# A change to a kernel

A Trainium2 kernel in raw Bass for eight cores. Each change is traced through the code before it is run; then its result is given, and at the end why.

## The inputs

From the reference program:

~~~python
D_MODEL = 2048
BATCH = 8
SEQ = 2048
DEPTH = 1
HEAD_DIM = 64
MIX_WIDTH = D_MODEL
DIFF_WIDTH = MIX_WIDTH // 2
DIFF_HEADS = DIFF_WIDTH // (2 * HEAD_DIM)
SWA_WIDTH = MIX_WIDTH - DIFF_WIDTH
SWA_Q_HEADS = SWA_WIDTH // HEAD_DIM
SWA_KV_HEADS = SWA_Q_HEADS // 4
SWA_GROUP = SWA_Q_HEADS // SWA_KV_HEADS
WINDOW = 128
Q_BLOCK = 128
D_FF = -(-8 * D_MODEL // (3 * 256)) * 256
RMS_EPS = 1e-5
DIFF_Q_COLS = DIFF_HEADS * 2 * HEAD_DIM
DIFF_K_COLS = DIFF_HEADS * 2 * HEAD_DIM
DIFF_V_COLS = DIFF_HEADS * 2 * HEAD_DIM
SWA_Q_COLS = SWA_Q_HEADS * HEAD_DIM
SWA_K_COLS = SWA_KV_HEADS * HEAD_DIM
SWA_V_COLS = SWA_KV_HEADS * HEAD_DIM
IN_COLS = DIFF_Q_COLS + DIFF_K_COLS + DIFF_V_COLS + SWA_Q_COLS + SWA_K_COLS + SWA_V_COLS
def setup_inputs(seed: int = 0) -> dict:
    key = jax.random.key(seed)
    ks = jax.random.split(key, 16)
    f32 = jnp.float32
    nrm = lambda k, shape, s: jax.random.normal(k, shape, f32) * s
    return {
        "x": nrm(ks[0], (BATCH, SEQ, D_MODEL), 1.0),
        "attn_norm_w": 1.0 + nrm(ks[1], (DEPTH, D_MODEL), 0.02),
        "w_in": nrm(ks[2], (DEPTH, D_MODEL, IN_COLS), D_MODEL ** -0.5),
        "lambda_q1": nrm(ks[3], (DEPTH, HEAD_DIM), 0.1),
        "lambda_k1": nrm(ks[4], (DEPTH, HEAD_DIM), 0.1),
        "lambda_q2": nrm(ks[5], (DEPTH, HEAD_DIM), 0.1),
        "lambda_k2": nrm(ks[6], (DEPTH, HEAD_DIM), 0.1),
        "subln_w": 1.0 + nrm(ks[7], (DEPTH, 2 * HEAD_DIM), 0.02),
        "sinks": nrm(ks[8], (DEPTH, SWA_Q_HEADS), 0.5),
        "w_out": nrm(ks[9], (DEPTH, MIX_WIDTH, D_MODEL), MIX_WIDTH ** -0.5),
        "ffn_norm_w": 1.0 + nrm(ks[10], (DEPTH, D_MODEL), 0.02),
        "w_gate": nrm(ks[11], (DEPTH, D_MODEL, D_FF), D_MODEL ** -0.5),
        "w_up": nrm(ks[12], (DEPTH, D_MODEL, D_FF), D_MODEL ** -0.5),
        "w_down": nrm(ks[13], (DEPTH, D_FF, D_MODEL), D_FF ** -0.5),
        "final_norm_w": 1.0 + nrm(ks[14], (D_MODEL,), 0.02),
    }
~~~

## The kernel

This version passes the check below. Parts that the changes do not touch are left out, as marked.

~~~python
import math
from dataclasses import dataclass, field
import numpy as np
import concourse.bass as bass
import concourse.mybir as mybir
from concourse.bass_utils import run_bass_kernel_spmd
F32 = mybir.dt.float32
BF16 = mybir.dt.bfloat16
AF = mybir.ActivationFunctionType
ALU = mybir.AluOpType
AX = mybir.AxisListType
S = 2048
D = 2048
NK = 16
GT = 512
EPS = 1e-5
LAMBDA_INIT = 0.8 - 0.6 * math.exp(-0.3 * 0)
SLOPE_D = [2.0 ** (-8.0 * (h + 1) / 8) for h in range(8)]
SLOPE_S = [2.0 ** (-8.0 * (h + 1) / 16) for h in range(16)]
NSLOT = 5
NOBF = 3
XAHEAD = 4
LAG = 2
THIRDS = [(0, 15), (15, 30), (30, 44)]
SPANS = [(t, 0, GT) for _ in range(2) for t in range(4)] + [(0, 0, GT), (1, 0, GT), (2, 0, GT),
                                                           (3, 0, 256), (3, 256, 384), (3, 384, GT)]
NSPAN = len(SPANS)
UNITS = ([("d", h) for h in range(7, 1, -1)] + [("w", c, i) for c in range(2) for i in range(4)]
         + [("d", 1), ("d", 0)])
KBUF = [0, 1, 0, 1, 0, 1] + [0] * 4 + [1] * 4 + [0, 1]
VBUF = [0, 0, 1, 1, 0, 0] + [1] * 8 + [0, 0]
VSET = {4: 2, 6: 4, 14: 3}
def heads_of(u):
    return [u[1], u[1]] if u[0] == "d" else [8 * u[1] + u[2], 8 * u[1] + 4 + u[2]]
def chunk_of(u):
    return u[1] if u[0] == "d" else 8 + 4 * u[1] + u[2]
def qk_columns():
    cols = [np.arange(128) + h * 128 for h in range(8)]
    cols += [np.arange(128) + 1024 + h * 128 for h in range(8)]
    for c in range(2):
        for i in range(4):
            a, b = 8 * c + i, 8 * c + 4 + i
            cols.append(np.concatenate([np.arange(64) + 3072 + a * 64, np.arange(64) + 3072 + b * 64]))
    cols += [np.arange(128) + 4096 + c * 128 for c in range(2)]
    return cols
def v_columns():
    cols = [np.concatenate([np.arange(128) + 2048 + h * 128 for h in (a, a - 1)]) for a in (7, 5, 3, 1)]
    return cols + [np.arange(256) + 4352]
def out_rows():
    rows = [np.arange(1024)]
    for c in range(2):
        for i in range(4):
            for hd in (8 * c + i, 8 * c + 4 + i):
                rows.append(1024 + hd * 64 + np.arange(64))
    return np.concatenate(rows)
@dataclass
class Dense:
    kind: str
    a: int
    tg: int
    pieces: list
    unit: int = 0
    count: int = 16
    cost: float = 1.0
    first: bool = False
    k0: int = 0
    bank: int = 0
    cols: tuple = (0, GT)
    sid: int = -1
    seq: int = 0
@dataclass
class Item:
    job: int
    mms: list
    exps: list
    blocks: list
    masks: list
    first: bool = False
    last: bool = False
BIAS_G = [(h, dd) for h in range(7, 1, -1) for dd in range(-3, 13)]
BIAS_D = [(0, h, d) for h in (1, 0) for d in range(5)] + [(1, h, d) for h in range(16) for d in range(2)]
BIAS_AT = {("g",) + b: n for n, b in enumerate(BIAS_G)}
BIAS_AT.update({b: len(BIAS_G) + n for n, b in enumerate(BIAS_D)})
NBIAS = len(BIAS_AT)
def far(h, d):
    return d > 0 and SLOPE_D[h] * (128 * (d - 1) + 1) > 124.0
def items_of(u, g, job):
    T0 = 4 * g
    out = []
    if u[0] == "d" and u[1] >= 2:
        h = u[1]
        for kt in range(T0):
            nq = sum(not far(h, T0 + j - kt) for j in range(4))
            if nq:
                b = BIAS_AT["g", h, T0 - kt]
                out.append(Item(job, [(kt, 0, nq, 0)], [(0, nq * 128, (b, b))],
                                [(kt, q, q * 128) for q in range(nq)], []))
        b = [BIAS_AT["g", h, -j] for j in range(4)]
        out.append(Item(job, [(T0, 0, 4, 0)], [(0, 512, (b[0], b[0]))],
                        [(T0, q, q * 128) for q in range(4)], [(0, 1, "C")]))
        out.append(Item(job, [(T0 + 1, 1, 3, 0), (T0 + 3, 3, 1, 384)],
                        [(0, 384, (b[1], b[1])), (384, 128, (b[3], b[3]))],
                        [(T0 + 1, q, (q - 1) * 128) for q in (1, 2, 3)] + [(T0 + 3, 3, 384)],
                        [(0, 1, "C"), (384, 1, "C")]))
        out.append(Item(job, [(T0 + 2, 2, 2, 0)], [(0, 256, (b[2], b[2]))],
                        [(T0 + 2, q, (q - 2) * 128) for q in (2, 3)], [(0, 1, "C")]))
    else:
        hd = heads_of(u)
        ds = range(2) if u[0] == "w" else [d for d in range(16) if not far(u[1], d)]
        for d in ds:
            qs = [q for q in range(4) if T0 + q - d >= 0]
            if not qs:
                continue
            b = tuple(BIAS_AT[int(u[0] == "w"), x, d] for x in hd)
            mask = [(qs[0] * 128, len(qs), "C")] if d == 0 else [(qs[0] * 128, len(qs), "P")] if u[0] == "w" else []
            out.append(Item(job, [(T0 + q - d, q, 1, q * 128) for q in qs], [(qs[0] * 128, len(qs) * 128, b)],
                            [(T0 + q - d, q, q * 128) for q in qs], mask))
    out[0].first = True
    out[-1].last = True
    return out
class Plan:
    def __init__(self):
        self.steps = []
        self.groups = []
        self.items = []
        self.jobs = []
        self.pieces = []
        self.piece_last = []
        self.slot = []
        self.slot_turn = []
        self.empty = {"q": 0, "k": 0, "v": 0, "x2": 0, "g": 0, "u": 0}
        self.banks = list(range(8))
        self.turn = 0
        self.rest = []
        self.done = 0
        self.build()
    def step(self, *s):
        self.steps.append(s)
    def bank(self):
        b = self.banks[self.turn % len(self.banks)]
        self.turn += 1
        return b
    def piece(self, *p):
        self.pieces.append(p)
        self.piece_last.append(-1)
        r = len(self.pieces) - 1
        slot = r if r <= NSLOT else (r - 1) % NSLOT
        self.slot.append(slot)
        self.slot_turn.append(self.slot[:r].count(slot) + 1)
        return r
    def follower(self, r):
        return None if r == NSLOT else r + NSLOT + (1 if r < NSLOT else 0)
    def begin(self, grp):
        n = len(self.groups)
        self.groups.append(grp)
        grp.bank = self.bank()
        grp.first = any(self.piece_last[r] < 0 for r in grp.pieces)
        kind = {"o": "x2", "d": "x2"}.get(grp.kind, grp.kind)
        self.empty[kind] += 1
        grp.seq = self.empty[kind]
        for r in grp.pieces:
            self.piece_last[r] = n
        return n
    def projections(self, units):
        out = []
        for n in units:
            u = UNITS[n]
            first_of_c = u[0] == "w" and u[2] == 0
            qrow = u[1] if u[0] == "d" else 16 + 4 * u[1] + u[2]
            r = self.piece("wi", qrow)
            out += [Dense("q", qrow, tg, [r], n) for tg in range(4)]
            if u[0] == "d" or first_of_c:
                krow = 8 + u[1] if u[0] == "d" else 24 + u[1]
                r = self.piece("wi", krow)
                out += [Dense("k", krow, tg, [r], n) for tg in range(4)]
            if n in VSET:
                rs = [self.piece("wv", VSET[n], half) for half in range(2)]
                out += [Dense("v", VSET[n], tt, rs, n, count=32, cost=0.5) for tt in range(8)]
        return out
    def whole(self, grp, empty=True):
        n = self.begin(grp)
        self.step("mm", n, 0, grp.count)
        if empty:
            self.step("ev", n)
        self.release(n)
        return n
    def release(self, n):
        for r in self.groups[n].pieces:
            if r in self.final and self.final[r] == id(self.groups[n]):
                if self.follower(r) is not None:
                    self.step("ld", self.follower(r))
    def stretch(self, groups):
        assert not self.rest
        self.rest = groups
        for grp in groups:
            for r in grp.pieces:
                self.final[r] = id(grp)
    def fill(self, cost):
        self.owed += cost
        while self.rest and self.owed >= 0.5:
            grp = self.rest[0]
            if self.done == 0:
                self.current = self.begin(grp)
            k = min(grp.count - self.done, max(1, int(self.owed / grp.cost + 0.5)))
            self.step("mm", self.current, self.done, self.done + k)
            self.owed -= k * grp.cost
            self.done += k
            if self.done == grp.count:
                self.rest.pop(0)
                self.done = 0
                self.step("ev", self.current)
                self.release(self.current)
                self.after_group()
    def after_group(self):
        for f in self.hooks:
            f()
    def flush(self):
        self.fill(1e6)
        self.owed = 0.0
    def run_jobs(self, jobs, reserve):
        lists = []
        for (n, g) in jobs:
            j = len(self.jobs)
            its = items_of(UNITS[n], g, j)
            first = len(self.items) + sum(len(x) for x in lists)
            lists.append(its)
            self.jobs.append((n, g, first, first + len(its) - 1))
        total = sum(len(x) for x in lists)
        work = sum((grp.count - (self.done if i == 0 else 0)) * grp.cost for i, grp in enumerate(self.rest))
        each = max(0.0, work - reserve * len(jobs)) / total
        boundary = min(reserve, work / len(jobs))
        for its in lists:
            for it in its:
                self.items.append(it)
                i = len(self.items) - 1
                self.step("qk", i)
                if i >= 1 and self.items[i - 1].masks:
                    self.step("mk", i - 1)
                self.fill(each / 2)
                self.later()
                if i >= LAG:
                    self.pv(i - LAG, boundary)
                self.fill(each / 2)
                self.rest_of_output()
    def pv(self, i, boundary):
        if self.items[i].first:
            self.fill(boundary)
        self.step("pv", i)
        if self.items[i].last:
            j = self.items[i].job
            self.step("f1", j)
            self.half_done.append(j)
            self.due.append([1, j])
    def rest_of_output(self):
        while self.half_done:
            self.step("f1b", self.half_done.pop(0))
    def later(self):
        for d in list(self.due):
            d[0] -= 1
            if d[0] < 0:
                self.due.remove(d)
                self.step("f2", d[1])
                self.step("tr", d[1])
    def drain(self, last_masks=True):
        n = len(self.items)
        if self.items[n - 1].masks:
            self.step("mk", n - 1)
        for i in range(n - LAG, n):
            self.fill(3)
            self.later()
            self.pv(i, 6)
            self.fill(3)
            self.rest_of_output()
        for _ in range(3):
            self.fill(3)
            self.later()
    def build(self):
        self.final = {}
        self.owed = 0.0
        self.due = []
        self.hooks = []
        self.half_done = []
        self.opening()
        self.banks, self.turn = [0, 1], 0
        nu = len(UNITS)
        for s in range(nu - 2):
            self.stretch(self.projections([s + 1]))
            self.run_jobs([(s, g) for g in range(4)], 12 if UNITS[s][0] == "d" else 6)
            self.flush()
        p = self.projections([nu - 1])
        self.stretch([p[4 * (i % 2) + i // 2] for i in range(8)])
        kept = self.rest[-2:]
        self.rest = self.rest[:-2]
        self.run_jobs([(nu - 2, g) for g in range(4)] + [(nu - 1, 0), (nu - 1, 1)], 6)
        self.flush()
        self.rest = kept
        self.run_jobs([(nu - 1, 2)], 12)
        self.flush()
        self.outproj_a(nu)
        self.outproj_b()
        self.ffn(0)
        self.ffn(1)
    def opening(self):
        q, k = self.piece("wi", UNITS[0][1]), self.piece("wi", 8 + UNITS[0][1])
        v = [[self.piece("wv", a, half) for half in range(2)] for a in range(2)]
        for r in range(NSLOT + 1):
            self.step("ld", r)
        waiting = []
        for tg in range(4):
            gq, gk = Dense("q", UNITS[0][1], tg, [q]), Dense("k", 8 + UNITS[0][1], tg, [k])
            gv = [Dense("v", a, 2 * tg + i, v[a], 2 * a, count=32, cost=0.5) for a in range(2) for i in range(2)]
            if tg == 3:
                for grp in (gq, gk, gv[1], gv[3]):
                    for r in grp.pieces:
                        self.final[r] = id(grp)
            self.step("x", tg, 0)
            if tg:
                self.step("rb", tg - 1)
            for n in waiting[:2]:
                self.step("ev", n)
            self.step("x", tg, 1)
            for n in waiting[2:]:
                self.step("ev", n)
            waiting = [self.begin(gq), self.begin(gk)]
            for i in range(NK):
                for n in waiting:
                    self.step("mm", n, i, i + 1)
            for n in waiting:
                self.release(n)
            waiting.append(self.whole(gv[0], False))
            self.step("S", tg, self.bank())
            waiting.append(self.whole(gv[1], False))
            self.step("B", tg, self.bank())
            waiting += [self.whole(x, False) for x in gv[2:]]
        self.step("rb", 3)
        for n in waiting:
            self.step("ev", n)
    def outproj_a(self, nu):
        self.step("xa", 0)
        while self.due:
            self.later()
        for d in range(1, XAHEAD):
            self.step("xa", d)
        groups = []
        for d in range(NK):
            r = self.piece("wo", d)
            groups += [Dense("o", d, tg, [r], sid=4 + tg) for tg in range(2)]
        groups[:6] = groups[0:6:2] + groups[1:6:2]
        for grp in groups:
            for r in grp.pieces:
                self.final[r] = id(grp)
        self.hooks = [self.square_last, self.next_x]
        self.sums = []
        self.rest = groups[:12]
        self.run_jobs([(nu - 1, 3)], 12)
        self.drain()
        self.flush()
        self.banks = list(range(8))
        self.step("wide")
        self.rest = groups[12:]
        for _ in range(3):
            self.fill(8)
            self.later()
        self.flush()
        self.step("xb")
        self.sums_out()
        self.hooks = []
        assert not self.due
    def next_x(self):
        grp = self.groups[-1]
        if grp.tg == 1 and grp.a + XAHEAD < NK:
            self.step("xa", grp.a + XAHEAD)
    def square_last(self):
        grp = self.groups[-1]
        self.step("sq", grp.sid, grp.a)
        self.sums_out()
        if grp.a:
            self.sums.append((grp.sid, grp.a))
    def sums_out(self):
        while self.sums:
            self.step("ac", *self.sums.pop(0))
    def outproj_b(self):
        groups = []
        for d in range(NK):
            r = self.piece("wo", d)
            groups += [Dense("o", d, tg, [r], sid=4 + tg) for tg in (2, 3)]
        self.stretch(groups)
        h2 = [(tg, k) for tg in (0, 1) for k in range(NK)]
        for n in range(32):
            self.fill(16)
            self.square_last()
            if n in (1, 2):
                self.step("S", 4 + n - 1, self.bank())
            if n in (3, 4):
                self.step("B", 4 + n - 3, self.bank())
            for _ in range(2):
                if n >= 4 and h2 and (h2[0][0] == 0 or n >= 5):
                    self.step("h2", *h2.pop(0))
            if n >= 3:
                self.step("xl", n + 5)
        self.sums_out()
        assert not h2
    def ffn(self, half):
        tgs = (2 * half, 2 * half + 1)
        n = 0
        h2 = [(tg, k) for k in range(NK) for tg in (2, 3)] if half == 0 else []
        fo = [(8 + tg, d) for d in range(NK) for tg in (0, 1)] if half == 1 else []
        sid = 6 if half == 0 else 8
        for j in range(3):
            if half == 0:
                self.step("rl", j)
        count = 0
        for t, (f0, f1) in enumerate(THIRDS):
            for f in range(f0, f1):
                for kind in ("g", "u"):
                    r = self.piece("w" + kind, f)
                    self.final[r] = 0
                    pair = [Dense(kind, f, tg, [r]) for tg in tgs]
                    self.final[r] = id(pair[1])
                    for grp in pair:
                        self.whole(grp)
                        count += 1
                        if count in (2, 3):
                            self.step("S", sid + count - 2, self.bank())
                        if count in (5, 6):
                            self.step("B", sid + count - 5, self.bank())
                        if count > 6 and h2:
                            self.step("h2", *h2.pop(0))
                            if len(h2) >= 3:
                                self.step("rl", 32 - len(h2) + 2)
                        if count > 6 and fo:
                            self.step("fo", *fo.pop(0))
                            if len(fo) % 2 == 0:
                                self.step("xr", 15 - len(fo) // 2)
                if half == 1 and t == 2 and f % 2:
                    self.step("lw", (f - f0) // 2)
            self.sums = []
            if half == 1 and t == 2:
                self.last_third()
                break
            for d in range(NK):
                r = self.piece("wd", d, t)
                pair = [Dense("d", d, tg, [r], count=f1 - f0, k0=t, sid=8 + tg) for tg in tgs]
                self.final[r] = id(pair[1])
                for grp in pair:
                    self.whole(grp)
                    if t == 2:
                        self.square_last()
            self.sums_out()
    def last_third(self):
        for d in range(7, NK):
            self.step("lw", d)
        fo = []
        for sid in range(10, NSPAN):
            tg, c0, c1 = SPANS[sid]
            for d in range(NK):
                self.whole(Dense("d", d, tg, [], count=14, k0=2, cols=(c0, c1), sid=sid))
                self.square_last()
                if sid > 10 and d == 1:
                    self.step("S", sid - 1, self.bank())
                if sid > 10 and d == 3:
                    self.step("B", sid - 1, self.bank())
                    fo += [(sid - 1, x) for x in range(NK)]
                if fo:
                    self.step("fo", *fo.pop(0))
                if fo and sid == 12:
                    self.step("fo", *fo.pop(0))
            self.sums_out()
        for f in fo:
            self.step("fo", *f)
        self.step("S", NSPAN - 1, self.bank())
        self.step("B", NSPAN - 1, self.bank())
        for d in range(NK):
            self.step("fo", NSPAN - 1, d)
def build_nc():
    nc = bass.Bass("TRN2", target_bir_lowering=False)
    PE, ACT, DVE, POOL, SP = nc.tensor, nc.scalar, nc.vector, nc.gpsimd, nc.sync
    plan = Plan()
    steps, groups, items, jobs, pieces = plan.steps, plan.groups, plan.items, plan.jobs, plan.pieces
    def din(name, shape):
        return nc.dram_tensor(name, shape, F32, kind="ExternalInput").ap()
    xT = din("xT", [D, S])
    wi = din("wi", [26, 128, 2048])
    wv = din("wv", [5, 2, 128, 2048])
    wo = din("wo", [16, 128, 2048])
    wg = din("wg", [44, 128, 2048])
    wu = din("wu", [44, 128, 2048])
    wd = din("wd", [16, 128, 44 * 128])
    params = din("params", [128, 448])
    out = nc.dram_tensor("out", [D, S], F32, kind="ExternalOutput").ap()
    x2s = nc.dram_tensor("x2s", [32, 128, GT], F32, kind="Internal").ap()
    out_k = out.rearrange("(k p) n -> p k n", p=128)
    xT_k = xT.rearrange("(k p) n -> p k n", p=128)
    base = 16512
    at_a, at_b = base, base + 65536
    at_c = at_b + 65536
    at_e = at_c + 46592
    at_d = at_e + 8192
    at_f = at_d + NSLOT * 4096
    def at(name, shape, dt, offset):
        return nc.alloc_sbuf_tensor_at(name, shape, dt, offset=offset)
    hT = at("hT", [128, NK, S], BF16, at_a)
    X2 = at("X2", [128, NK, 1024], F32, at_a)
    stage = [at(f"stage{i}", [128, NK, GT], F32, at_b + i * 32768) for i in range(2)]
    OB = at("OB", [128, NK, S], BF16, at_b)
    Qb = [at(f"Q{i}", [128, S], BF16, at_c + i * 4096) for i in range(2)]
    Kb = [at(f"K{i}", [128, S], BF16, at_c + 8192 + i * 4096) for i in range(2)]
    Vd = [at(f"Vd{i}", [128, 16, 2, 130], BF16, at_c + 16384 + i * 8448) for i in range(2)]
    Vs = at("Vs", [128, 16, 4, 66], BF16, at_c + 16384 + 8448)
    pT = at("pT", [128, 3, 2, GT], BF16, at_c + 33280)
    ost = at("ost", [128, 4, 128], F32, at_c + 39424)
    sqo = at("sqo", [128, 4, 128], F32, at_c + 41472)
    obf = at("obf", [128, NOBF, 4, 128], BF16, at_c + 43520)
    sq_in = at("sq_in", [128, 3, GT], F32, at_c + 33280)
    acc_in = [at(f"acc_in{i}", [128, GT], F32, at_c + 39424 + i * 2048) for i in range(2)]
    sqr = at("sqr", [128, 2, GT], F32, at_c)
    sg = at("sg", [128, 2, GT], F32, at_c + 4096)
    act = at("act", [128, 15, 1024], BF16, at_c + 8192)
    XS = at("XS", [128, 8, GT], F32, at_c + 16384)
    RS = at("RS", [128, 3, GT], F32, at_c + 39424)
    rbc = at("rbc", [128, 4, GT], F32, at_e)
    wr = at("wr", [128, NSLOT, 2048], BF16, at_d)
    wx = at("wx", [128, 2048], BF16, at_c + 4096)
    place = {"at": at_f}
    def const(name, shape, dt):
        n = 2 if dt == BF16 else 4
        for q in shape[1:]:
            n *= q
        t = at(name, shape, dt, place["at"])
        place["at"] += (n + 31) // 32 * 32
        return t
    ident = const("ident", [128, 128], BF16)
    identf = const("identf", [128, 128], F32)
    maskC = const("maskC", [128, 128], BF16)
    maskP = const("maskP", [128, 128], BF16)
    Tg = const("Tg", [128, 16], F32)
    Td = const("Td", [128, 5], F32)
    bias = const("bias", [128, NBIAS], F32)
    par = const("par", [128, 448], F32)
    sinkp = const("sinkp", [128, 16], F32)
    nw = par[:, 0:48].rearrange("p (a k) -> p a k", a=3)
    sinkbc = par[:, 48:64]
    sublnbc = par[:, 64:192]
    lam4 = par[:, 192:448].rearrange("p (a e) -> p a e", a=4)
    ones = const("ones", [128, 4], F32)
    nh = const("nh", [128, 4], F32)
    lsm = const("lsm", [128, 8], F32)
    nlam = const("nlam", [128, 1], F32)
    vv = const("vv", [128, NSPAN, 4], F32)
    rst = const("rst", [128, NSPAN, 4], F32)
    rr = const("rr", [128, 2, 4], F32)
    rn = const("rn", [128, 4], F32)
    ssq = const("ssq", [128, 4], F32)
    vq = const("vq", [128, 4], F32)
    rq = const("rq", [128, 4], F32)
    den = const("den", [128, 2, 4], F32)
    rden = const("rden", [128, 2, 4], F32)
    assert place["at"] <= 16481 + 212863, place["at"]
    ps = nc.alloc_psum_tensor("ps", [128, 8, GT], F32)
    def sem(name):
        return nc.alloc_semaphore(name)
    s_set_pool, s_set_dve, s_set_act = sem("s_set_pool"), sem("s_set_dve"), sem("s_set_act")
    s_par = sem("s_par")
    s_x = [[sem(f"s_x{i}{q}") for q in range(4)] for i in range(2)]
    s_w = [sem(f"s_w{i}") for i in range(NSLOT + 1)]
    s_wl = [sem(f"s_wl{d}") for d in range(NK)]
    s_xa = [sem(f"s_xa{d}") for d in range(NK)]
    s_xl = [sem(f"s_xl{i}") for i in range(8)]
    s_xt = [sem(f"s_xt{i}") for i in range(8)]
    s_rl = [sem(f"s_rl{i}") for i in range(3)]
    s_st = [sem(f"s_st{d}") for d in range(NK)]
    s_sl = sem("s_sl")
    s_dg = sem("s_dg")
    s_qk = sem("s_qk")
    s_pv = sem("s_pv")
# ... lines 576 to 600 left out
    for it in items:
        e = []
        for m in range(2):
            ne += len(it.exps)
            e.append(ne)
        exp_end.append(e)
        nm += 1 if it.masks else 0
        mk_end.append(nm)
    for j, (n, g, a, b) in enumerate(jobs):
        if UNITS[n][0] == "d":
# ... lines 611 to 615 left out
    for s in steps:
        if s[0] == "ev":
            grp = groups[s[1]]
            kind = {"k": "q", "d": "o"}.get(grp.kind, grp.kind)
            seq[kind] += 1
            grp.seq = seq[kind]
            if kind == "q":
                qk_ready[grp.kind, grp.a, grp.tg] = grp.seq
            if grp.kind == "o" or grp.kind == "d" and grp.k0 == 2:
                x2_at[grp.sid, grp.a] = grp.seq
            if kind == "v":
# ... lines 627 to 631 left out
    def q_row(u):
        return u[1] if u[0] == "d" else 16 + 4 * u[1] + u[2]
    def k_row(u):
        return 8 + u[1] if u[0] == "d" else 24 + u[1]
    def v_set(u):
        return (7 - u[1]) // 2 if u[0] == "d" else 4
    def v_block(n, kt, m):
        u = UNITS[n]
        if u[0] == "d":
            return Vd[VBUF[n]][:, kt, 1 - u[1] % 2, :]
        return Vs[:, kt, 2 * u[1] + m, :]
    def pv_place(n, m, q):
        if UNITS[n][0] == "w":
            return 5 + m, q * 66
        return (5 + m, q * 130) if q < 3 else (7, m * 130)
    def tile_of(tg, d, c0=0, c1=GT):
        return X2[:, d, tg % 2 * GT + c0:tg % 2 * GT + c1]
    def acc_of(sid):
        tg, c0, c1 = SPANS[sid]
        return acc_in[tg % 2][:] if sid < 4 else rbc[:, 2 + tg % 2, c0:c1]
    def rbc_of(sid):
        tg, c0, c1 = SPANS[sid]
        return rbc[:, tg if sid < 4 else tg % 2, c0:c1]
    def kept(d, f):
        return OB[:, d % 8 * 2 + f // 7, d // 8 * 1024 + f % 7 * 128:d // 8 * 1024 + (f % 7 + 1) * 128]
    def score_bank(i, m):
        return 2 + (2 * i + m) % 3
    def slot(r):
        s = plan.slot[r]
        return wr[:, s, :] if s < NSLOT else wx[:]
    def turned(j):
        return s_tr[j % NOBF], 64 * (j // NOBF + 1)
    def pe_program():
        freed = [None] * 8
        st = {"x2": 0, "glu": 0, "third": -1}
        def take(b, sem_, value):
            if freed[b] is not None:
                PE.wait_ge(*freed[b])
            freed[b] = (sem_, value)
        def inputs(n, grp, i):
            if grp.kind == "q" and grp.unit == 0:
                PE.wait_ge(s_hT, grp.tg * 16 + i + 1)
            if grp.kind == "o" and i == 0 and grp.a == 0:
                last_j = len(jobs) - 4 + grp.tg
                for j in range(last_j - NOBF + 1, last_j + 1):
                    PE.wait_ge(*turned(j))
            if grp.kind == "g" and i == 0 and grp.a == 0:
                PE.wait_ge(s_h2, 16 * (grp.tg + 1) if grp.tg < 2 else 64)
            if grp.kind == "d" and i == 0 and st["third"] != (grp.tg // 2, grp.k0):
                PE.wait_ge(s_glu, st["glu"] - 2)
            if grp.kind == "d" and i == grp.count - 1 and st["third"] != (grp.tg // 2, grp.k0):
                PE.wait_ge(s_glu, st["glu"])
                st["third"] = (grp.tg // 2, grp.k0)
        def dense(n, a, b):
            grp = groups[n]
            if a == 0:
                take(grp.bank, n_sum[grp.kind], grp.seq)
                if not grp.pieces and grp.sid == 10:
                    PE.wait_ge(s_wl[grp.a], 32)
                if grp.first:
                    for r in grp.pieces:
                        PE.wait_ge(s_w[plan.slot[r]], 16 * plan.slot_turn[r])
            for i in range(a, b):
# ... lines 695 to 702 left out
                else:
# ... lines 704 to 706 left out
                    ins = PE.matmul(out=ps[:, grp.bank, c0:c1],
                                    lhsT=w[:, i * 128:(i + 1) * 128] if grp.pieces else kept(grp.a, i),
                                    rhs=rhs[:, i, c + c0:c + c1], start=(i == 0), stop=(i == grp.count - 1))
                if i == grp.count - 1:
                    ins.then_inc(s_dg, 1)
            if grp.kind == "u" and b == grp.count:
                st["glu"] += 1
        def scores(i):
# ... lines 715 to 733 left out
        def values(i):
# ... lines 735 to 737 left out
            if it.first:
# ... lines 739 to 744 left out
                st["opened"] = set()
                if u[0] == "w" and jobs[it.job - 1][0] != n and UNITS[n - 1][0] == "d":
                    PE.wait_ge(s_von, 3)
            if it.masks:
# ... lines 749 to 760 left out
        def sums(sid, b):
            acc = acc_of(sid)
            n = (SPANS[sid][2] - SPANS[sid][1]) // 128
            take(b, s_v, sid + 1)
            PE.wait_ge(s_ac, ac_done[sid])
            for j in range(n):
                ins = PE.matmul(out=ps[:, b, j:j + 1], lhsT=acc[:, j * 128:(j + 1) * 128], rhs=ones[:, 0:1],
                                start=(j == 0), stop=True, skip_group_check=True)
            ins.then_inc(s_S, 1)
        def spread(sid, b):
            take(b, s_rb, sid + 1)
            PE.wait_ge(s_rs, sid + 1)
            for j in range((SPANS[sid][2] - SPANS[sid][1]) // 128):
                ins = PE.matmul(out=ps[:, b, j * 128:(j + 1) * 128],
                                lhsT=rst[:, sid, j:j + 1].broadcast_to([128, 128]), rhs=identf[:],
                                start=(j == 0), stop=True, skip_group_check=True)
            ins.then_inc(s_B, 1)
# ... lines 778 to 795 left out
    def act_program():
        st = {"ring": 0}
        b_at = {}
        def exps(i):
            it = items[i]
            if i == 0:
                ACT.wait_ge(s_ac, 60)
            if i >= 3:
                ACT.wait_ge(s_pv, i - 2)
            for m in range(2):
                ACT.wait_ge(s_qk, 2 * i + m + 1)
                for (col, nc_, b) in it.exps:
                    ACT.activation(out=pT[:, i % 3, m, col:col + nc_], in_=ps[:, score_bank(i, m), col:col + nc_],
                                   func=AF.Exp, scale=0.125, bias=bias[:, b[m]:b[m] + 1]).then_inc(s_exp, 1)
        def square(sid, k, src):
            if k == 0:
                if sid >= 2:
                    ACT.wait_ge(s_S, min(sid - 1, 10))
                dst = acc_of(sid)
            else:
# ... lines 816 to 822 left out
        def empty(n):
            grp = groups[n]
            if grp.kind == "v":
                ACT.wait_ge(s_dg, n + 1)
# ... lines 827 to 843 left out
        def rstd_out(sid):
            ACT.wait_ge(s_B, sid + 1)
            if sid in (4, 5):
                ACT.wait_ge(s_qke, 104)
            elif sid in (6, 7):
                ACT.wait_ge(s_h2, 32)
            elif sid in (8, 9):
                ACT.wait_ge(s_h2, 64)
            elif sid >= 10:
                ACT.wait_ge(s_fo, 32)
            ACT.activation(out=rbc_of(sid), in_=ps[:, b_at[sid], 0:SPANS[sid][2] - SPANS[sid][1]],
                           func=AF.Copy).then_inc(s_rb, 1)
        def constants():
            ACT.wait_ge(s_set_dve, 4)
            ACT.activation(out=lsm[:, 2:4], in_=lsm[:, 0:2], func=AF.Exp).then_inc(s_set_act, 1)
            ACT.wait_ge(s_set_pool, 12)
            for h in range(16):
                ACT.activation(out=sinkp[:, h:h + 1], in_=Td[:, 0:1], func=AF.Exp, scale=SLOPE_S[h],
                               bias=sinkbc[:, h:h + 1]).then_inc(s_set_act, 1)
# ... lines 863 to 885 left out
    def dve_program():
        st = {"sq": 0, "ac": 0, "dch": 0, "h2": 0, "x2": {}}
        sq_at = {}
        def chained(ins):
            ins.then_inc(s_dch, 1)
            st["dch"] += 1
        def add_square(sid, k):
            DVE.wait_ge(s_sq, sq_at[sid, k])
            if st["ac"]:
                DVE.wait_ge(s_ac, st["ac"])
            r = st["ac"]
            acc = acc_of(sid)
            src = sq_in[:, r % 3, :] if sid < 4 else sqr[:, r % 2, SPANS[sid][1]:SPANS[sid][2]]
            st["ac"] += 1
            DVE.tensor_tensor(out=acc, in0=acc, in1=src, op=ALU.add).then_inc(s_ac, 1)
        def prepare(tg, half):
# ... lines 902 to 910 left out
            if half:
                for k in range(7, NK):
                    add_square(tg, k)
        def empty(n):
            grp = groups[n]
            if grp.kind in ("v", "g"):
                return
# ... lines 918 to 934 left out
            else:
                if grp.kind == "o" and grp.tg >= 2:
                    j = 2 * grp.a + grp.tg - 2
                    DVE.wait_ge(s_xl[j % 8], 16 * (j // 8 + 1))
# ... lines 939 to 984 left out
        def head_squares(j):
            DVE.wait_ge(s_fr, j + 1)
            chained(DVE.tensor_tensor(out=sqo[:], in0=ost[:], in1=ost[:], op=ALU.mult))
            DVE.wait_ge(s_dch, st["dch"])
            chained(DVE.tensor_reduce(out=ssq[:], in_=sqo[:], axis=AX.X, op=ALU.add))
            DVE.wait_ge(s_dch, st["dch"])
            DVE.tensor_scalar(out=vq[:], in0=ssq[:], scalar1=1.0 / 128, scalar2=EPS, op0=ALU.mult,
                              op1=ALU.add).then_inc(s_vq, 1)
# ... lines 993 to 1007 left out
        def normalised(j):
            DVE.wait_ge(s_rq, diff_seq[j])
            if j >= NOBF:
                DVE.wait_ge(*turned(j - NOBF))
            for q in range(4):
                ins = DVE.scalar_tensor_tensor(out=obf[:, j % NOBF, q, :], in0=ost[:, q, :], scalar=rq[:, q:q + 1],
                                               in1=sublnbc, op0=ALU.mult, op1=ALU.mult)
            ins.then_inc(s_obf, 1)
# ... lines 1016 to 1029 left out
        def final(sid, d):
            tg, c0, c1 = SPANS[sid]
            if d == 0:
                DVE.wait_ge(s_rb, sid + 1)
            DVE.wait_ge(s_x2, x2_at[sid, d])
            dst = tile_of(tg, d, c0, c1)
            DVE.scalar_tensor_tensor(out=dst, in0=dst, scalar=nw[:, 2, d:d + 1], in1=rbc_of(sid),
                                     op0=ALU.mult, op1=ALU.mult).then_inc(s_fo, 1)
# ... lines 1038 to 1103 left out
    def pool_program():
        st = {"set": 0}
        def made(ins):
            ins.then_inc(s_set_pool, 1)
            st["set"] += 1
        def selected(tile, op, fill, base_, pattern, cm):
            POOL.wait_ge(s_set_pool, st["set"])
            made(POOL.affine_select(out=tile[:], in_=tile[:], compare_op=op, fill=fill, base=base_, pattern=pattern,
                                    channel_multiplier=cm))
        def source(name, a, *more):
            if name == "wi":
                return wi[a], 2048
            if name == "wv":
                return wv[a, more[0]], 2048
            if name == "wd":
                f0, f1 = THIRDS[more[0]]
                return wd[a][:, f0 * 128:f1 * 128], (f1 - f0) * 128
            return {"wo": wo, "wg": wg, "wu": wu}[name][a], 2048
        def load(r):
            if r >= len(pieces):
                return
            if r > NSLOT:
                POOL.wait_ge(s_dg, plan.piece_last[before[r]] + 1)
            src, n = source(*pieces[r])
            POOL.dma_start(out=slot(r)[:, 0:n], in_=src).then_inc(s_w[plan.slot[r]], 16)
        def load_kept(d):
            if d == 0:
                POOL.wait_ge(s_dg, last_in[0] + 1)
            if d == 8:
                POOL.wait_ge(s_dg, last_in[1] + 1)
            for h in range(2):
                f0 = (THIRDS[2][0] + 7 * h) * 128
                c = d // 8 * 1024
                POOL.dma_start(out=OB[:, d % 8 * 2 + h, c:c + 896], in_=wd[d][:, f0:f0 + 896]).then_inc(s_wl[d], 16)
        before = {plan.follower(r): r for r in range(len(pieces))}
        last_in = [max(n for n, grp in enumerate(groups) if grp.kind == "u" and grp.tg // 2 == h) for h in range(2)]
        load(0)
        load(1)
# ... lines 1142 to 1161 left out
        last3 = max(b for (n, g, a, b) in jobs if n == 3)
        first4 = min(j for j, (n, g, a, b) in enumerate(jobs) if n == 4)
        for s in steps:
            if s[0] == "ld" and s[1] > NSLOT:
                load(s[1])
            elif s[0] == "S":
# ... lines 1168 to 1181 left out
    def sp_program():
        st = {"fo": 0, "sq": 64}
        sq_at = {}
        def x_load(tg):
            if tg == 1:
                SP.wait_ge(s_w[3], 16)
            if tg >= 2:
                SP.wait_ge(s_hT, 16 * (tg - 1))
                SP.wait_ge(s_sq, 16 * (tg - 1))
            for q in range(4):
                SP.dma_start(out=stage[tg % 2][:, 4 * q:4 * q + 4, :],
                             in_=xT_k[:, 4 * q:4 * q + 4, tg * GT:(tg + 1) * GT]).then_inc(s_x[tg % 2][q], 16)
        def second_half_x(j):
            d, tg = j // 2, 2 + j % 2
            if j >= 8:
                SP.wait_ge(s_xt[j % 8], 16 * (j // 8))
                SP.wait_ge(s_sq, sq_at[(j - 8) // 2, 2 + j % 2])
            SP.dma_start(out=XS[:, j % 8, :],
                         in_=xT[d * 128:(d + 1) * 128, tg * GT:(tg + 1) * GT]).then_inc(s_xl[j % 8], 16)
        SP.dma_start(out=par[:], in_=params).then_inc(s_par, 16)
        x_load(0)
        for tg in range(1, 4):
            x_load(tg)
        for s in steps:
            if s[0] == "xa":
                d = s[1]
                if d == 0:
# ... lines 1209 to 1256 left out
            elif s[0] == "xr":
                d = s[1]
                SP.wait_ge(s_st[d], 32)
                SP.dma_start(out=X2[:, d, :].rearrange("p (t n) -> p t n", t=2),
                             in_=x2s[2 * d:2 * d + 2].rearrange("j p n -> p j n")).then_inc(s_xa[d], 16)
        for d in range(NK):
            SP.wait_ge(s_st[d], 32)
        SP.wait_ge(s_sl, 16 * (16 * (NSPAN - 12) + 4 * 2))
# ... lines 1265 to 1270 left out
_NC_CACHE = {}
def kernel(x, attn_norm_w, w_in, lambda_q1, lambda_k1, lambda_q2, lambda_k2, subln_w, sinks, w_out,
# ... lines 1273 to 1276 left out
    def by_column(w, cols):
        return w[:, cols].reshape(-1, 128, len(cols)).transpose(1, 0, 2).reshape(128, -1)
# ... lines 1279 to 1281 left out
    shared = {
# ... lines 1283 to 1288 left out
        "params": f(np.concatenate([w.reshape(16, 128).T for w in norms] + [np.tile(v, (128, 1)) for v in small], axis=1)),
# ... lines 1290 to 1297 left out
~~~

## The check

Each version is built for the chip and then run in the instruction-level simulator with its race detector on. The run must end, and the outputs must be finite and agree with the reference within bounds. A version can fail by a data race, a semaphore race, a deadlock, NaN or inf, wrong values, a read of memory that it has not written, or a refusal by the build. The simulator fills memory that was never written with NaN and refuses most reads of bytes that still belong to an earlier tile. The race detector takes semaphore waits and drains, with what follows from them, as order. Queue order serves between TensorE's matmuls and transposes, except in the row-tile case below; on another engine it does not order a compute instruction's write after an earlier compute instruction's read, whatever the distance. It also counts as data races, when nothing orders them, two engines on one PSUM bank and 32-partition quadrant, reads included; two matmuls from different row tiles of one tiling mode into one bank and quadrant; and two Pool instructions in which different Q7 cores both read or both write the same 16 partitions, the cores being counted from each operand's start partition. A wait on an engine's compute instruction covers its earlier compute instructions. Most reads of SBUF or PSUM bytes last written under another tensor's name are refused, padding included.

## Change 1, to the kernel above

~~~diff
--- before.py
+++ after.py
@@ -289,14 +289,10 @@
             self.flush()
         p = self.projections([nu - 1])
         self.stretch([p[4 * (i % 2) + i // 2] for i in range(8)])
-        kept = self.rest[-2:]
-        self.rest = self.rest[:-2]
+        kept = self.rest.pop()
         self.run_jobs([(nu - 2, g) for g in range(4)] + [(nu - 1, 0), (nu - 1, 1)], 6)
         self.flush()
-        self.rest = kept
-        self.run_jobs([(nu - 1, 2)], 12)
-        self.flush()
-        self.outproj_a(nu)
+        self.outproj_a(nu, kept)
         self.outproj_b()
         self.ffn(0)
         self.ffn(1)
@@ -335,12 +331,7 @@
         self.step("rb", 3)
         for n in waiting:
             self.step("ev", n)
-    def outproj_a(self, nu):
-        self.step("xa", 0)
-        while self.due:
-            self.later()
-        for d in range(1, XAHEAD):
-            self.step("xa", d)
+    def outproj_a(self, nu, kept):
         groups = []
         for d in range(NK):
             r = self.piece("wo", d)
@@ -351,7 +342,10 @@
                 self.final[r] = id(grp)
         self.hooks = [self.square_last, self.next_x]
         self.sums = []
-        self.rest = groups[:12]
+        self.asked = 0
+        self.rest = [kept] + groups[:3]
+        self.run_jobs([(nu - 1, 2)], 12)
+        self.rest += groups[3:12]
         self.run_jobs([(nu - 1, 3)], 12)
         self.drain()
         self.flush()
@@ -368,10 +362,14 @@
         assert not self.due
     def next_x(self):
         grp = self.groups[-1]
-        if grp.tg == 1 and grp.a + XAHEAD < NK:
-            self.step("xa", grp.a + XAHEAD)
+        want = 2 if grp.kind == "k" else grp.a + 3 if grp.tg == 0 else grp.a + 1 + XAHEAD
+        while self.asked < min(want, NK):
+            self.step("xa", self.asked)
+            self.asked += 1
     def square_last(self):
         grp = self.groups[-1]
+        if grp.sid < 0:
+            return
         self.step("sq", grp.sid, grp.a)
         self.sums_out()
         if grp.a:
~~~

### Trace

1. Hunks in order.
 - build: `kept = self.rest.pop()` holds back only the K projection of span 3 of unit 15. The separate `run_jobs([(nu - 1, 2)], 12)` and its flush leave build, and `kept` goes to outproj_a.
 - outproj_a, head: `xa 0`, `while self.due: self.later()` and `xa 1..3` go. These touched X2 (same bytes as hT), s_xa and the f2/tr steps.
 - outproj_a, body: `self.asked = 0`, rest is `[kept] + groups[:3]` during job (15,2), then `groups[3:12]` is added for job (15,3).
 - next_x: asks for xa steps by a count `want`.
 - square_last: returns when `grp.sid < 0`.

2. Projection order. `p[4 * (i % 2) + i // 2]` gives q0,k0,q1,k1,q2,k2,q3,k3, so `pop()` takes k3. Job (15,2) reads K and Q up to span 2. q3 and k3 are needed only by job (15,3). k3 heads the rest list, so it precedes that job. Closed.

3. Do the xa loads overwrite hT while k3 still reads it? X2[:, d] and hT[:, d] are the same 4096 bytes. After k3, `want = 2` puts xa 0 and xa 1 behind k3's ev step. The wait for d == 0 is among the lines left out of sp_program, so the ordering itself is not confirmed here. The step order is suitable: k3 is the last projection.

4. Is each xa asked for before its tile is emptied? After k3: 0 and 1. After o0 tg0: `want` 3, so xa 2. After o1 tg0: xa 3. After o2 tg0: xa 4. Then o0 tg1 wants 5 (nothing new), o1 tg1 6, o2 tg1 7, o3 tg0 6, o3 tg1 8, up to `min(want, NK)` = 16. Every d is asked for before its group's ev. Closed.

5. square_last on k3: sid is -1, so it returns with no sq step. The o groups have sid 4 or 5, and `ACT.wait_ge(s_S, min(sid - 1, 10))` asks for 3 or 4, which the opening's four sums meet. sqr covers Q0's bytes. The square steps already ran beside unit 15's scores, and ACT has passed `ACT.wait_ge(s_qk, ...)` for job (15,2)'s first item, which follows unit 14's scores. Closed for Q0, provided the left-out Q index alternates by unit.

6. Item counts. Unit 15 is ("d", 0), with slope 0.5. `far` at d=3 is 0.5*257 = 128.5 > 124, so d is 0, 1, 2 and each job has three items. Name them x,y,z for job (15,1), A,B,C for (15,2), D,E,F for (15,3).

7. Fill in job (15,2). Work is 16 + 48 = 64, each = 52/3 = 17.33, boundary 12.
 - A: 9 of k3, then later(), pv y, then 7 of k3 (done: ev, xa 0, xa 1) and 1 of o0 tg0.
 - B: 9 of o0 tg0; pv z; 6 more (done); 3 of o1 tg0.
 - C: 8 of o1 tg0; later(); pv A with boundary 12, giving 5 of o1 (done) and 7 of o2 tg0; then 9 of o2 (done).
 The rest list is empty and owed is 0 when the job's loop ends.

8. Question: is o0 tg0 started before its input's transposes are asked for? It waits on turned of `last_j` = `len(jobs) - 4`, job (15,0). The last pv of (15,0) comes at item y, where due gets [1, j]. later() at z makes it 0, and later() at A makes it -1, so f2 and tr are emitted in A before the o0 tg0 matmul. This wait can be met.

9. The same question for o0 tg1, the next group (`groups[3]` after the reordering). It waits on `last_j` = `len(jobs) - 3`, job (15,1). The last item of (15,1), z, has its pv at B, after B's later(). later() at C makes the count 0, which is not below 0. So f2 and tr of (15,1) come at D's later(), in the next run_jobs. The removed `while self.due: self.later()` would have emitted them before any tg1 group.

10. Fill in job (15,3). The rest is 9 groups, 144 matmuls; each = (144 - 12)/3 = 44, so each/2 = 22. The order at D is `self.step("qk", i)`, then `self.fill(each / 2)`, then `self.later()`. The fill of 22 begins o0 tg1, emits all 16 matmuls, then `self.step("ev", self.current)`, the hook's sq, and 6 matmuls of o1 tg1. Only after that come f2 and tr of (15,1).

11. What each engine does with that list:
 - PE, at o0 tg1's first matmul: `PE.wait_ge(*turned(j))` for (15,1). s_tr for that slot must grow by 64, which needs its tr step.
 - tr reads obf, written by DVE in `normalised(j)`, ending in `ins.then_inc(s_obf, 1)`.
 - DVE takes steps in plan order. `ev` of o0 tg1 comes before f2 of (15,1), and emptying that bank needs the group's matmuls to end (`ins.then_inc(s_dg, 1)` at `i == grp.count - 1`).
 The cycle: PE waits for the transposes, these for `normalised` on DVE, and DVE is held at the ev that waits for PE. VectorE's queue is strict FIFO by the Trainium skill's page on PSUM, so DVE cannot pass the ev.

12. Could f1b, emitted at B, already run `normalised`? The dispatch lines are left out. The plan has f1, f1b, f2 for a job; diff_output, head_squares and normalised are the matching stages on DVE, with Pool making rq between the last two. f2 is then `normalised`, just ahead of tr. Even with tr on a free queue, its source would be missing. ACT has a like problem: the sq of o0 tg1 needs the emptied tile.

13. Remaining places. wo 0 to 2 follow k14 and the two value pieces, released before job (15,2), so their loads do not depend on the stalled part. Slots and banks 0 and 1 keep their order. The stalled s_tr count has no other producer.

14. Weighing. Step 3 stays open on left-out lines but has a plausible order. Steps 9 to 11 give a cycle fixed by the plan's arithmetic, independent of timing, with only the left-out f2 dispatch as a doubt. The forecast is that PE, DVE and the transposes wait on each other at the first tg1 output group.

Verdict before the run: it deadlocks (chance of passing: 10 in 100).

### Result

The version deadlocked.

~~~text
DeadlockException: Deadlock detected!
simulate(): machine quiescent with 5 timeline(s) still parked — deadlock:
  Core 0: PE waits for SP, SP waits for DVE, DVE waits for PE.
  Core 0: PE is stuck at I-7628 (EventSemaphore, just before kernel.py:705): s_tr1 (Sem190) is 1280 and must be >= 1344. SP I-26836 (DmaTransposeAnt, kernel.py:1222) would add 16, but comes 1 instruction after I-26835, where SP is stuck; 3 more instructions would add to it.
  Core 0: SP is stuck at I-26835 (EventSemaphore, just before kernel.py:1222): s_obf (Sem207) is 29 and must be >= 30. DVE I-23503 (TensorScalarPtr, kernel.py:1011) would add 1, but comes 10 instructions after I-23493, where DVE is stuck; 2 more instructions would add to it.
  Core 0: DVE is stuck at I-23493 (EventSemaphore, just before kernel.py:947): s_dg (Sem186) is 147 and must be >= 148. PE I-7644 (Matmult, kernel.py:705) would add 1, but comes 16 instructions after I-7628, where PE is stuck; 636 more instructions would add to it.
  Core 0: PL is stuck at I-25878 (EventSemaphore, just before kernel.py:1126): s_dg (Sem186) is 147 and must be >= 148. PE I-7644 (Matmult, kernel.py:705) would add 1, but comes 16 instructions after I-7628, where PE is stuck; 636 more instructions would add to it.
  Core 0: ACT is stuck at I-20511 (EventSemaphore, just before kernel.py:820): s_x2 (Sem208) is 3 and must be >= 4. DVE I-23494 (TensorTensor, kernel.py:947) would add 1, but comes 1 instruction after I-23493, where DVE is stuck; 284 more instructions would add to it.
~~~

## Trying a fix

Steps 9 to 11 found this cycle. PE at I-7628 is the first tg1 group waiting for s_tr1 1344; SP at I-26835 needs s_obf 30 for job (15,1)'s transposes; DVE at I-23493 waits for s_dg 148, the end of that same group. Job (15,1)'s f2 and tr must precede it.

~~~diff
--- before.py
+++ after.py
@@ -346,4 +346,6 @@
         self.rest = [kept] + groups[:3]
         self.run_jobs([(nu - 1, 2)], 12)
+        while self.due:
+            self.later()
         self.rest += groups[3:12]
         self.run_jobs([(nu - 1, 3)], 12)
~~~

After job (15,2)'s loop, due holds only job (15,1), at 0, and its f1b came at B. One later() puts f2 and tr before D's first fill, so DVE reaches them before the tg1 ev. The tg0 groups stay in job (15,2), and their three emptied tiles show s_x2 at 3. What remains is the early xa loads and squares, whose left-out waits could hide a race; s_tr counts and banks keep their order. Chance of passing: 85 in 100.

The patched version passed the check.

The run confirms that job (15,1)'s `f2` and `tr`, placed before item D, end the cycle, and that no second fault lay behind it in the simulator; the patched version was not run on a chip. The patch cures the fault and keeps the change: k3 and the three tg0 groups stay in job (15,2). It gives up only the delay of those two steps past D's scores and first fill. That the early `xa` loads and squares are ordered on lines left out is shown only by the pass.

## Why change 1 failed

The rule: waits stand in plan order on each queue, and a cycle of them never ends. It comes from the code and the message, and for VectorE from the strict FIFO on the skill page. Before the change, `while self.due: self.later()` emitted job (15,1)'s deferred steps before any `o` group. A chip would hang too, the waits being unsatisfiable.

The trace in hindsight. Steps 9 to 11 decided the case, and they hold. Step 12 guessed, over left-out dispatch lines, that `normalised` comes with `f2`; the message bears it out by putting I-23503 behind the stuck `ev` on DVE. Step 3, left open on unprinted `sp_program` lines, is settled only for the simulator: the patched version keeps the same `next_x` and k3 order. Step 5 leaned on an unprinted Q buffer choice, which the pass bears out in the same measure.

To carry over. When a change alters the order between deferred steps and the groups that read their results, check each queue that runs a deferred step. There the step must not stand behind a wait for a group that needs its result. Here DVE's wait is the `ev` of the tg1 group; a place behind that group's matmuls alone would not close this cycle, since the transposes are issued from SP. One group too early can close a cycle through an in-order engine.
